# A change to a kernel

A Trainium2 kernel in Tile. Each change is traced through the code before it is run; then its result is given, and at the end why.

## The inputs

From the reference program:

~~~python
D_MODEL = 1024
BATCH = 1
SEQ = 128
DEPTH = 1
DEC_BATCH = 1
DEC_SEQ = 1024
PAST_LEN = 128
GRID_W = 64
N_ATT_HEADS = 8
DIFF_HEAD_DIM = 64
V_HEAD_DIM = 2 * DIFF_HEAD_DIM
QK_WIDTH = N_ATT_HEADS * 2 * DIFF_HEAD_DIM
D_ATT = N_ATT_HEADS * V_HEAD_DIM
D_LRU = 1024
N_LRU_BLOCKS = 8
LRU_BLOCK = D_LRU // N_LRU_BLOCKS
CONV_WIDTH = 4
LRU_C = 8.0
D_MIX = D_ATT + D_LRU
SPLITS = (QK_WIDTH, 2 * QK_WIDTH, 2 * QK_WIDTH + D_ATT, 2 * QK_WIDTH + 2 * D_ATT, 2 * QK_WIDTH + 2 * D_ATT + D_LRU)
D_IN_TOTAL = 2 * QK_WIDTH + 2 * D_ATT + 2 * D_LRU
ROPE_BASE = 10000.0
Q_BLOCK = 128
EPS = 1e-6
kernel_name = "hybrid_diffattn_rglru_prefix_step"
_drawn_inputs = setup_inputs
def setup_inputs(seed: int = 0) -> dict:
    key = jax.random.key(seed)
    ks = jax.random.split(key, 32)
    f32 = jnp.float32
    nrm = lambda k, s, sc: jax.random.normal(k, s, f32) * sc
    a0 = jax.random.uniform(ks[20], (DEPTH, 2, D_LRU), f32, 0.9, 0.999)
    s0 = a0 ** (1.0 / LRU_C)
    return {
        "x_prompt": nrm(ks[0], (BATCH, SEQ, D_MODEL), 1.0),
        "x_sample": nrm(ks[1], (DEC_BATCH, DEC_SEQ, D_MODEL), 1.0),
        "cache_k": nrm(ks[2], (DEC_BATCH, DEPTH, PAST_LEN, N_ATT_HEADS, 2 * DIFF_HEAD_DIM), 1.0),
        "cache_v": nrm(ks[3], (DEC_BATCH, DEPTH, PAST_LEN, N_ATT_HEADS, V_HEAD_DIM), 1.0),
        "state_lru": nrm(ks[4], (DEC_BATCH, DEPTH, 2, D_LRU), 0.5),
        "c": nrm(ks[5], (DEC_BATCH, D_MODEL), 1.0),
        "c_ctx": nrm(ks[6], (D_MODEL,), 1.0),
        "w_ada": nrm(ks[7], (DEPTH, D_MODEL, 3 * D_MODEL), 0.5 * D_MODEL ** -0.5),
        "b_ada": nrm(ks[8], (DEPTH, 3 * D_MODEL), 0.02),
        "g_pre": 1.0 + nrm(ks[9], (DEPTH, D_MODEL), 0.02),
        "w_in": nrm(ks[10], (DEPTH, D_MODEL, D_IN_TOTAL), D_MODEL ** -0.5),
        "lambda_q1": nrm(ks[11], (DEPTH, DIFF_HEAD_DIM), 0.1),
        "lambda_k1": nrm(ks[12], (DEPTH, DIFF_HEAD_DIM), 0.1),
        "lambda_q2": nrm(ks[13], (DEPTH, DIFF_HEAD_DIM), 0.1),
        "lambda_k2": nrm(ks[14], (DEPTH, DIFF_HEAD_DIM), 0.1),
        "g_subln": 1.0 + nrm(ks[15], (DEPTH, V_HEAD_DIM), 0.02),
        "conv_w": nrm(ks[16], (DEPTH, CONV_WIDTH, D_LRU), CONV_WIDTH ** -0.5),
        "conv_b": nrm(ks[17], (DEPTH, D_LRU), 0.02),
        "w_rgate": nrm(ks[18], (DEPTH, 2, N_LRU_BLOCKS, LRU_BLOCK, LRU_BLOCK), LRU_BLOCK ** -0.5),
        "b_rgate": nrm(ks[19], (DEPTH, 2, D_LRU), 0.02),
        "w_igate": nrm(ks[21], (DEPTH, 2, N_LRU_BLOCKS, LRU_BLOCK, LRU_BLOCK), LRU_BLOCK ** -0.5),
        "b_igate": nrm(ks[22], (DEPTH, 2, D_LRU), 0.02),
        "lru_lambda": jnp.log(s0) - jnp.log1p(-s0),
        "w_out": nrm(ks[23], (DEPTH, D_MIX, D_MODEL), D_MIX ** -0.5),
        "g_post": 1.0 + nrm(ks[24], (DEPTH, D_MODEL), 0.02),
    }
def setup_inputs(seed=0):
    import zlib
    import numpy as np
    out = dict(_drawn_inputs(seed))
    spreads = {}
    factors = {'cache_k': 8.0,
     'cache_v': 8.0,
     'state_lru': 3.653,
     'g_pre': 2.991,
     'lambda_q1': 3.533,
     'lambda_k1': 8.0,
     'lambda_q2': 8.0,
     'lambda_k2': 8.0,
     'g_subln': 26.343,
     'b_rgate': 8.0,
     'b_igate': 7.495,
     'g_post': 22.65}
    for name, (base, spread) in spreads.items():
        noise = np.random.default_rng([zlib.crc32(name.encode()), seed]).standard_normal(out[name].shape)
        drawn = base * np.exp(spread * noise) if base else spread * noise
        out[name] = __import__('jax').numpy.asarray(drawn.astype(out[name].dtype))
    for name, factor in factors.items():
        out[name] = (out[name] * factor).astype(out[name].dtype)
    return out
~~~

## The kernel

This version passes the check below. Parts that the changes do not touch are left out, as marked.

~~~python
from contextlib import ExitStack
import numpy as np
import concourse.bass as bass
import concourse.tile as tile
from concourse import mybir
from concourse._compat import with_exitstack
from concourse.masks import make_identity
F32 = mybir.dt.float32
F32R = mybir.dt.float32r
F16 = mybir.dt.float16
I32 = mybir.dt.int32
AF = mybir.ActivationFunctionType
ALU = mybir.AluOpType
AX = mybir.AxisListType
PSUM = bass.MemoryType.PSUM
DRAM = bass.MemoryType.DRAM
P = 128
D = 1024
KT = D // P
NH = 8
HD = 64
CTX = 128
LAT = 1024
T = CTX + LAT
CH = 384
NCH = T // CH
KEYS = CTX + LAT
NT = T // P
UW = 1158
# ... lines 30 to 32 left out
SC = 32.0
LAM_INIT = 0.2
GRID_W = 64
GROUPS = [(8, 9, 10, 11), (12, 13, 14, 15), (0, 1, 2, 3), (4, 5)]
AMONG = (1, 2, 3, 4, 5, 6)
LAG = 4
EVERY = 1
NTILES = NH * NT
BYPOOL = (0, 1, 2, 5)
SOLO = 5
BEGIN = {0: (4, 0), 1: (0, 4), 2: (4, 0), 3: (4, 4)}
SPANS = ((124, 4, 48), (72, 49, 71))
def wt(n):
    return {4: 1.3}.get(n % 9, 1.0)
def _granules():
    out = dict(BEGIN)
    for count, a, b in SPANS:
        done, phase = 0, 0
        for n in range(a, b + 1):
            left = count - done
            want = count * sum(wt(i) for i in range(a, n + 1)) / sum(wt(i) for i in range(a, b + 1)) - done
            first = 1 if phase == 3 else 0
            if n % 9 == 4 and n > 4:
                first = (4 - phase) % 4
                second = 3 if want > first + 1.5 else 0
            elif phase == 0:
                second = 3
            elif phase == 3:
# ... lines 61 to 64 left out
            if n == NTILES - 1:
                first, second = first + second, 0
# ... lines 67 to 77 left out
VEC_OFF = {}
# ... lines 79 to 84 left out
def hybrid_step_kernel(ctx: ExitStack, tc: tile.TileContext, io):
    nc = tc.nc
    V, S, G, PE = nc.vector, nc.scalar, nc.gpsimd, nc.tensor
    const = ctx.enter_context(tc.tile_pool(name="const", bufs=1))
    dr = ctx.enter_context(tc.tile_pool(name="dr", bufs=1, space=DRAM))
    def f(ap):
        return ap.bitcast(F32)
    def move(out, in_):
# ... lines 93 to 98 stand in the diff
        PE.matmul(out, lhsT=ll, rhs=rh, start=False, stop=stop)
    qs = [dr.tile([P, NT, 4, P], F16, name=f"qs{h}") for h in range(NH)]
    ks = dr.tile([P, NH, 2, T + CTX], F16, name="ks")
    vs = [dr.tile([P, 2, 2, 10, P], F16, name=f"vs{i}") for i in range(NH // 2)]
    sgs = [dr.tile([P, T], F32, name=f"sgs{h}") for h in range(NH)]
    mixg = [dr.tile([P, NT, len(g), 2, P] if i < 2 else [P, len(g), 2, T], F32R, name=f"mix{i}")
            for i, g in enumerate(GROUPS)]
    mix = {kt: mixg[i][:, :, j] if i < 2 else mixg[i][:, j] for i, g in enumerate(GROUPS) for j, kt in enumerate(g)}
    gate_d = dr.tile([2, D], F32, name="gate_d")
    ctx.enter_context(tc.manual_schedule())
    vec = const.tile([P, NVEC], F32, name="vec")
    nc.sync.dma_start(out=vec, in_=io["vecs"])
# ... lines 111 to 113 left out
    ident = const.tile([P, P], F32, name="ident")
    onesf = const.tile([P, P], F32, name="onesf")
    epsc = const.tile([P, 1], F32, name="epsc")
    G.memset(onesf, 1.0)
    G.memset(epsc, EPS)
    make_identity(nc, ident)
    epsh = const.tile([P, NH], F32, name="epsh")
    lam = const.tile([P, 1], F32, name="lam")
# ... lines 122 to 127 stand in the diff
    stout = const.tile([P, 16], F32, name="stout")
    sc1 = const.tile([P, 2, KT], F32, name="sc1")
    sh1 = const.tile([P, 2, KT], F32, name="sh1")
    cs = const.tile([P, KT, 2], F32, name="cs")
    picks = const.tile([P, 2, 2], F32, name="picks")
    pick = const.tile([P, 2, 2], F32R, name="pick")
    G.memset(picks, 0.0)
    for w in range(2):
        G.memset(picks[:, w, w:w + 1], 1.0)
    V.tensor_copy(out=pick, in_=picks)
    def newton(k, x, y, t):
        yi = y.bitcast(I32)
        if k == 1:
            V.tensor_scalar(out=yi, in0=x.bitcast(I32), scalar1=0x7FFFFFFF, scalar2=1, op0=ALU.bitwise_and,
                            op1=ALU.logical_shift_right)
        elif k == 2:
            V.tensor_scalar(out=yi, in0=yi, scalar1=-1, scalar2=0x5EF759DF, op0=ALU.mult, op1=ALU.add)
        elif k % 3 == 0:
            V.tensor_tensor(out=t, in0=y, in1=y, op=ALU.mult)
        elif k % 3 == 1:
            V.tensor_tensor(out=t, in0=t, in1=x, op=ALU.mult)
# ... lines 149 to 154 stand in the diff
    wo_raws = {}
    def load_wo(kt, half):
        if half and kt in (6, 7):
            if kt == 6:
                wo_raws["last"] = kp.tile([P, 2, 512], F32, tag="vt", name="wor67")
# ... lines 160 to 162 left out
        nc.sync.dma_start(out=wo_raws[kt, half], in_=io["w_out"][kt * P:(kt + 1) * P, half * 512:(half + 1) * 512])
    wos = {}
    def split_wo(kt, half, eng=G):
        wh = kp.tile([P, 512], F32R, tag="woh", name=f"woh{kt}_{half}", bufs=8)
        wl = kp.tile([P, 512], F32R, tag="wol", name=f"wol{kt}_{half}", bufs=8)
        S.copy(out=wh, in_=wo_raws[kt, half])
        split_lo(eng, wl, wo_raws[kt, half], wh)
# ... lines 170 to 174 left out
    def load_v(h):
        vts[h] = kp.tile([P, 2, 10, P], F16, tag="vt", name=f"vt{h}")
        nc.sync.dma_start(out=vts[h], in_=vs[h // 2][:, h % 2])
    def load_q(n):
        h, i = tiles[n]
        qts[h, i] = kp.tile([P, 4, P], F16, tag="qt", name=f"qt{h}_{i}", bufs=5)
# ... lines 181 to 185 left out
        move(out=lts[g, t].rearrange("p k s c -> p (k s) c"), in_=src.rearrange("p k s c -> p (k s) c"))
    with ExitStack() as pa:
        psa = pa.enter_context(tc.tile_pool(name="psa", bufs=1, space=PSUM))
        def big(name):
            return psa.tile([P, 3, 512], F32, tag="big", name=name)
# ... lines 191 to 198 stand in the diff
            order.append((20 + n // 2, n % 2))
            if n in AMONG:
                h = AMONG.index(n)
                order.append((12 + h // 2, h % 2))
            if n + 1 < NH:
                order.append((16 + (n + 1) // 2, (n + 1) % 2))
        for pr in range(4):
            order += [(b + pr, m) for b in ((0, 4, 8) if pr else (0, 8, 4)) for m in range(2)]
# ... lines 207 to 233 stand in the diff
        def tick():
# ... lines 235 to 267 stand in the diff
            V.tensor_tensor(out=cs, in0=cs, in1=cond, op=ALU.mult)
            V.tensor_scalar(out=gsub, in0=vcol("g_subln"), scalar1=LAM_INIT - 1.0, scalar2=None, op0=ALU.mult)
            def softplus():
                z, az, ez, s_, s2, pz = (sp.tile([P, 16], F32, name=f"sp{i}") for i in range(6))
                V.tensor_scalar(out=z, in0=vcol("lru_lambda"), scalar1=-1.0, scalar2=None, op0=ALU.mult)
                V.tensor_tensor(out=az, in0=z, in1=vcol("lru_lambda"), op=ALU.min)
                S.activation(out=ez, in_=az, func=AF.Exp)
                V.tensor_scalar(out=s_, in0=ez, scalar1=2.0, scalar2=None, op0=ALU.add)
                V.reciprocal(out=s_, in_=s_)
                V.tensor_tensor(out=s_, in0=s_, in1=ez, op=ALU.mult)
                V.tensor_tensor(out=s2, in0=s_, in1=s_, op=ALU.mult)
                V.memset(pz, 1.0 / 17.0)
                for n in range(15, 0, -2):
                    V.tensor_tensor(out=pz, in0=pz, in1=s2, op=ALU.mult)
                    V.tensor_scalar(out=pz, in0=pz, scalar1=1.0 / n, scalar2=None, op0=ALU.add)
                V.tensor_tensor(out=pz, in0=pz, in1=s_, op=ALU.mult)
                V.tensor_scalar(out=z, in0=z, scalar1=0.0, scalar2=None, op0=ALU.max)
                V.scalar_tensor_tensor(out=z, in0=pz, scalar=2.0, in1=z, op0=ALU.mult, op1=ALU.add)
                V.tensor_scalar(out=spn, in0=z, scalar1=-8.0, scalar2=None, op0=ALU.mult)
                V.tensor_scalar(out=spp, in0=z, scalar1=8.0, scalar2=None, op0=ALU.mult)
            softplus()
# ... lines 289 to 311 stand in the diff
                for i in range(4):
                    PE.transpose(t4[:, i], modr[half, part][:, i * P:(i + 1) * P], ident[0:2, 0:2])
                kk = part * 8 + half * 4
                V.tensor_tensor(out=modT[:, kk:kk + 4], in0=t4,
                                in1=vec[:, ba + kk:ba + kk + 4].unsqueeze(2).to_broadcast([P, 4, 2]), op=ALU.add)
            def scales(half):
                k0 = half * 4
                for w in range(2):
# ... lines 320 to 325 stand in the diff
            def modulate(k, eng=V, hi=S):
                for w, a, b in ((1, 0, CTX), (0, CTX, T)):
                    if eng is V:
                        V.tensor_scalar(out=xt[k][:, a:b], in0=xt[k][:, a:b], scalar1=sc1[:, w, k:k + 1],
                                        scalar2=sh1[:, w, k:k + 1], op0=ALU.mult, op1=ALU.add)
                    else:
                        S.activation(out=xt[k][:, a:b], in_=xt[k][:, a:b], func=AF.Identity, scale=sc1[:, w, k:k + 1],
                                     bias=sh1[:, w, k:k + 1])
                if hi is S:
                    S.copy(out=hTh[k], in_=xt[k])
# ... lines 336 to 410 stand in the diff
            lprod = lamv[:, 0::2, :]
            lsum = const.tile([P, 2], F32, name="lsum")
            nsc = const.tile([P, 1], F32, name="nsc")
            def use():
                V.tensor_tensor(out=lprod, in0=lamv[:, 0::2, :], in1=lamv[:, 1::2, :], op=ALU.mult)
                V.tensor_reduce(out=lsum, in_=lprod, axis=AX.X, op=ALU.add)
                S.activation(out=lsum, in_=lsum, func=AF.Exp)
                V.tensor_tensor(out=lam, in0=lsum[:, 0:1], in1=lsum[:, 1:2], op=ALU.subtract)
                V.tensor_scalar(out=lam, in0=lam, scalar1=LAM_INIT, scalar2=None, op0=ALU.add)
# ... lines 420 to 422 left out
                V.reciprocal(out=nsc, in_=nsc)
# ... lines 424 to 427 left out
        lp = lp_.enter_context(tc.tile_pool(name="lp", bufs=2, reuse_waits="tile"))
        cw0 = VEC_OFF["conv_w"][0]
        cb0 = VEC_OFF["conv_b"][0]
        xp = [lp.tile([P, UW + 3], F32, tag="xp", name=f"xp{i}") for i in range(2)]
        for t_ in xp:
            G.memset(t_[:, 0:1], 0.0)
            G.memset(t_[:, 129:131], 0.0)
# ... lines 435 to 445 stand in the diff
            u = lp.tile([P, UW], F32, tag="u", name=f"u{n}")
            V.tensor_scalar(out=u, in0=x_[:, 0:UW], scalar1=vec[:, cw0 + n:cw0 + n + 1],
                            scalar2=vec[:, cb0 + n:cb0 + n + 1], op0=ALU.mult, op1=ALU.add)
            for j in range(1, 4):
                V.scalar_tensor_tensor(out=u, in0=x_[:, j:j + UW], scalar=vec[:, cw0 + 8 * j + n:cw0 + 8 * j + n + 1],
                                       in1=u, op0=ALU.mult, op1=ALU.add)
            uh = lp.tile([P, UW], F32R, tag="uh", name=f"uh{n}", bufs=1)
            S.copy(out=uh, in_=u)
            blk[n] = {"u": u, "uh": uh}
        def load_gw(n):
            gw = lp.tile([P, 4, P], F32, tag="gw", name=f"gw{n}", bufs=1)
            nc.sync.dma_start(out=gw[:, 0:2], in_=io["w_rgate"][:, n].rearrange("d p c -> p d c"))
            nc.sync.dma_start(out=gw[:, 2:4], in_=io["w_igate"][:, n].rearrange("d p c -> p d c"))
            blk["gw", n] = gw
        def round_gw(n):
            gwh = lp.tile([P, 4, P], F32R, tag="gwh", name=f"gwh{n}", bufs=1)
# ... lines 462 to 471 left out
        def gate(n, d, kind):
# ... lines 473 to 478 left out
            b0 = VEC_OFF["b_igate" if kind else "b_rgate"][0] + 8 * d + n
# ... lines 480 to 504 left out
        def scan(n, d):
# ... lines 506 to 508 left out
            s0 = VEC_OFF["state_lru"][0] + sidx
            step = 1 if d == 0 else -1
            for b0, b1, init in ((0, CTX, 0.0), (ULAT, ULAT + LAT, vec[:, s0:s0 + 1])):
                V.tensor_tensor_scan(out=h_[:, b0:b1][:, ::step], data0=a_[:, b0:b1][:, ::step],
# ... lines 513 to 527 stand in the diff
        def mixed(n):
            sg, hf = blk[n]["sg"], blk[n]["w", 0]
            for a, b, o in ((0, CTX, 0), (CTX, T, ULAT - CTX)):
                V.tensor_tensor(out=sg[:, a:b], in0=sg[:, a:b], in1=hf[:, a + o:b + o], op=ALU.mult)
        def mix_split(n):
            sg = blk[n]["sg"]
            mh = lp.tile([P, T], F32R, tag="a", name=f"lmh{n}")
            ml = lp.tile([P, T], F32R, tag="a", name=f"lml{n}")
            V.tensor_copy(out=mh, in_=sg)
            split_lo(V, ml, sg, mh)
            blk[n]["mix"] = (mh, ml)
# ... lines 539 to 552 stand in the diff
                    blk["q0"] = lp.tile([P, T + CTX], F32, tag="u", name="qfq0")
                qk_chunk(0, 0, blk["q0"], j)
        def qk_chunk(which, h, t_, j):
# ... lines 556 to 563 stand in the diff
        for n in range(NH):
            p = n - 1
            round_gw(n)
            if p >= 0:
# ... lines 568 to 576 left out
                gated(p, 1)
            gaccs = []
            for j in range(NCH):
                acc = small(f"g{n}_{j}")
# ... lines 581 to 595 stand in the diff
            asg = None
            if n in AMONG:
                h = AMONG.index(n)
                haccs = []
                for j in range(NCH):
                    acc = small(f"ga{h}_{j}")
# ... lines 602 to 615 stand in the diff
            gate(n, 0, 0)
            next_chunk(n, 0)
            if p >= 0:
                mixed(p)
# ... lines 620 to 627 left out
        def finish_state():
            nc.sync.dma_start(out=io["o_state"], in_=stout)
# ... lines 630 to 639 left out
        cosT = lp.tile([P, LAT], F32, tag="uh", name="cosT", bufs=1)
# ... lines 641 to 652 left out
        def qk_block(which, h):
            name = f"{'qk'[which]}{h}"
            w_ = T + CTX if which else T
            first = (which, h) == (0, 0)
            t_ = blk["q0"] if first else lp.tile([P, T + CTX], F32, tag="u", name=f"qf{name}")
            unit = qksc[:, which, h:h + 1]
            d = {}
            def squares():
                d["sq"] = lp.tile([P, 1], F32, tag="qsq", name=f"sq{name}")
                junk = lp.tile([P, T + CTX], F32, tag="a", name=f"j{name}")
                S.activation(out=junk[:, :w_], in_=t_[:, :w_], func=AF.Square, accum_out=d["sq"])
            def context_keys():
                tp = small(f"ktp{h}")
                PE.transpose(tp[:, :P], t_[:, :CTX], ident)
                ko = lp.tile([P, P], F32, tag="ko", name=f"ko{h}")
                S.copy(out=ko, in_=tp[:, :P])
                nc.sync.dma_start(out=io["o_k"][:, h * P:(h + 1) * P], in_=ko)
# ... lines 670 to 683 stand in the diff
                rope(t_, name)
            def halves():
                d["hl"] = lp.tile([P, 2, T + CTX], F16, tag="w", name=f"hl{name}")
                hi, lo = (d["hl"][:, x, :w_] for x in range(2))
                S.activation(out=hi, in_=t_[:, :w_], func=AF.Copy, scale=unit)
                V.scalar_tensor_tensor(out=lo, in0=t_[:, :w_], scalar=unit, in1=hi, op0=ALU.mult, op1=ALU.subtract)
            def send():
                for part in range(2):
                    for mp in range(2):
                        half = d["hl"][64 * mp:64 * mp + 64, part]
                        if which:
                            r = 64 * (mp ^ part)
                            nc.sync.dma_start(out=ks[r:r + 64, h, mp], in_=half)
                        else:
                            for r in (slice(0, 64), slice(64, 128)):
                                nc.sync.dma_start(out=qs[h][r, :, 2 * part + mp],
# ... lines 700 to 716 left out
        def v_block(pr):
            vf = [lp.tile([P, 10, P], F32, tag="gs0", name=f"vf{pr}_{m}") for m in range(2)]
            vmx = lp.tile([P, 2, 10], F32, tag="vmx", name=f"vmx{pr}")
            for m in range(2):
                nc.sync.dma_start(out=vf[m][:, 9], in_=io["cache_v"][:, (2 * pr + m) * P:(2 * pr + m + 1) * P])
            def vmax(t):
                for m in range(2):
                    V.tensor_reduce(out=vmx[:, m, t:t + 1], in_=vf[m][:, t], axis=AX.X, op=ALU.max, apply_absolute_value=True)
            hi, lo = wts[place[8 + pr, 0] // 2]
            for t in range(NT):
                acc = small(f"v{pr}_{t}")
                a3 = acc[:, :2 * P].rearrange("p (m c) -> p m c", m=2)
                c = slice(t * P, (t + 1) * P)
# ... lines 730 to 742 stand in the diff
            V.tensor_reduce(out=vm, in_=vmx, axis=AX.X, op=ALU.max)
            vr = lp.tile([2, 1], F32, tag="vr", name=f"vr{pr}")
            vb = lp.tile([2, P], F32, tag="vb", name=f"vb{pr}")
            sgv = lp.tile([P, 2], F32, tag="sgv", name=f"sgv{pr}")
            def peak():
                tp = small(f"vmt{pr}")
                PE.transpose(tp[0:2, :P], vm, ident)
                V.tensor_reduce(out=vr, in_=tp[0:2, :P], axis=AX.X, op=ALU.max)
                V.tensor_scalar(out=vr, in0=vr, scalar1=2.0 ** -100, scalar2=None, op0=ALU.max)
                V.tensor_scalar(out=vr.bitcast(I32), in0=vr.bitcast(I32), scalar1=0x7F800000, scalar2=None,
                                op0=ALU.bitwise_and)
                V.reciprocal(out=vr, in_=vr)
                V.tensor_scalar(out=vb, in0=onesf[0:2], scalar1=vr, scalar2=VSC, op0=ALU.mult, op1=ALU.mult)
            def spread():
                tp = small(f"vmu{pr}")
# ... lines 758 to 778 left out
        def gate_step(i):
            half, k = divmod(i, KT)
            c = slice(half * 512, (half + 1) * 512)
            if k % 2 == 0:
                grow["raw"] = lp.tile([P, 2, 512], F32, tag="sg", name=f"gwa{i}")
                nc.sync.dma_start(out=grow["raw"], in_=io["w_ada"][k * P:(k + 2) * P, 2 * D + half * 512:2 * D + half * 512 + 512]
                                  .rearrange("(k p) c -> p k c", p=P))
            raw = grow["raw"][:, k % 2]
            def add():
# ... lines 788 to 794 left out
            def split(w):
                s_ = grow["sum"][w]
                both = grow["hl"] = lp.tile([P, 2, 512], F32R, tag="gw", name=f"ghl{half}{w}", bufs=1)
                S.copy(out=both[:, 0], in_=s_)
                split_lo(V, both[:, 1], s_, both[:, 0])
            def total(w):
                if w == 0:
                    grow["acc"] = small(f"gacc{half}")
                acc = grow["acc"]
# ... lines 804 to 806 left out
            def bias():
                acc = grow["acc"]
# ... lines 809 to 820 left out
        for i in range(2 * KT):
            after(20 + 3 * i, (lambda i=i: gate_step(i)))
        for pr in range(NH // 2):
            for m in range(2):
                qk_block(0, 2 * pr + m)
            if pr == 0:
                v_block(pr)
            for m in range(2):
                qk_block(1, 2 * pr + m)
            if pr:
                v_block(pr)
        def g_block(pool, h):
            gaccs = []
            for j in range(NCH):
                acc = small(f"ga{h}_{j}")
# ... lines 836 to 845 stand in the diff
            tick()
        lp_.close()
        kp = ctx.enter_context(tc.tile_pool(name="kp", bufs=2, side="right", reuse_waits="tile"))
        gp_ = pa.enter_context(tc.tile_pool(name="gp", bufs=1, reuse_waits="tile"))
# ... lines 850 to 856 left out
        after(2, lambda: [split_wo(kt, 0, V if kt % 2 else G) for kt in GROUPS[0][:2]])
        after(3, lambda: [split_wo(kt, 0, V if kt % 2 else G) for kt in GROUPS[0][2:]])
# ... lines 859 to 869 left out
    with ExitStack() as pb:
        psb = pb.enter_context(tc.tile_pool(name="psb", bufs=2, space=PSUM, reuse_waits="tile"))
        kb = pb.enter_context(tc.tile_pool(name="kb", bufs=1, reuse_waits="tile"))
# ... lines 873 to 876 left out
        def small(name, tag):
            return psb.tile([P, 512], F32, tag=tag, name=name, bufs=1)
# ... lines 879 to 897 left out
        def out_evac(po, first, t, half, shared=False):
# ... lines 899 to 918 left out
        def scores(n, mp, between=None):
# ... lines 920 to 927 left out
            total = d["sm"] if mp else kqs[h][:, i:i + 1]
# ... lines 929 to 931 left out
            unit = back[:, h:h + 1]
# ... lines 933 to 976 left out
        def pv(n):
# ... lines 978 to 983 left out
            acc = small(f"pv{n}", "pv")
# ... lines 985 to 996 left out
        def gates(h):
            heads[h]["sg"] = kb.tile([P, T], F32, tag="x2", name=f"sga{h}")
# ... lines 999 to 1010 left out
        def scale(h):
# ... lines 1012 to 1015 left out
        def turn_use(out, h, j):
            sg = heads[h]["sg"][:, j * CH:(j + 1) * CH].rearrange("p (i c) -> p i c", i=3)
            V.scalar_tensor_tensor(out=sg, in0=out, scalar=gsub, in1=sg, op0=ALU.mult, op1=ALU.mult)
        def store(h, eng, mo, c):
            sg = heads[h]["sg"][:, c]
# ... lines 1021 to 1171 left out
        def gate_rows():
# ... lines 1173 to 1175 left out
            gb["junk"] = kp.tile([P, D], F32, tag="vt", name="junk")
# ... lines 1177 to 1211 left out
        bank = {"i": 0}
        def whole_unit(t, half, ready=None):
# ... lines 1214 to 1220 left out
        def last_tile(t, before_):
# ... lines 1222 to 1227 left out
            for x, (half, a, b) in enumerate(pieces):
                po = small(f"last{x}", ("po", "pv")[x]) if x < 2 else big(f"last{x}")[:, 0]
                c = slice(half * 512 + a, half * 512 + b)
                acc = acc_o[t][:, c]
# ... lines 1232 to 1288 left out
def _rope_tables():
    half = HD // 2
    nf = half // 2
    inv = (np.float32(10000.0) ** (-np.arange(nf, dtype=np.float32) * np.float32(2.0) / np.float32(half))).astype(np.float32)
# ... lines 1293 to 1304 left out
def _layouts(inputs):
# ... lines 1306 to 1315 left out
    xT = np.concatenate([xp, xs], axis=0).T.reshape(KT, P, T).transpose(1, 0, 2)
# ... lines 1317 to 1334 left out
def kernel(**inputs):
# ... lines 1336 to 1340 left out
    arrays, io = {}, {}
    for name, arr in host.items():
        arrays[f"in_{name}_dram"] = arr
        io[name] = nc.dram_tensor(f"in_{name}_dram", arr.shape, mybir.dt.from_np(arr.dtype), kind="ExternalInput").ap()
    for name, shape in _OUTS:
        io[name] = nc.dram_tensor(f"out_{name}_dram", shape, F32, kind="ExternalOutput").ap()
# ... lines 1347 to 1353 left out
~~~

## The check

Each version is built for the chip and then run in the instruction-level simulator with its race detector on. The run must end, and the outputs must be finite and agree with the reference within bounds. A version can fail by a data race, a semaphore race, a deadlock, NaN or inf, wrong values, a read of memory that it has not written, or a refusal by the build. The simulator fills memory that was never written with NaN and refuses most reads of bytes that still belong to an earlier tile. Tile gives a tile its slot at its first write; tiles of one tag take their slots in the order in which the code first writes them, while other ready work may be reordered; a deadlock over slots is found when the kernel is built.

## Change 1, to the kernel above

~~~diff
--- before.py
+++ after.py
@@ -93,6 +93,8 @@
         nc.sync.dma_start(out=f(out), in_=f(in_))
     def split_lo(eng, lo, val, hi):
         eng.tensor_tensor(out=lo, in0=val, in1=f(hi), op=ALU.subtract)
+    def split_lo16(eng, lo, val, hi):
+        eng.tensor_tensor(out=lo, in0=val, in1=hi, op=ALU.subtract)
     def mm3(out, lh, ll, rh, rl, start, stop):
         PE.matmul(out, lhsT=lh, rhs=rh, start=start, stop=False)
         PE.matmul(out, lhsT=lh, rhs=rl, start=False, stop=False)
@@ -122,6 +124,10 @@
     lsig = const.tile([P, 1], F32, name="lsig")
     qksc = const.tile([P, 2, NH], F32, name="qksc")
     back = const.tile([P, NH], F32, name="back")
+    uh = const.tile([P, 2], F32, name="uh")
+    wsq = const.tile([P, 48], F32, name="wsq")
+    wunit = const.tile([P, 48], F32, name="wunit")
+    winv = const.tile([P, 48], F32, name="winv")
     gsub = const.tile([P, 1], F32, name="gsub")
     spn = const.tile([P, 16], F32, name="spn")
     spp = const.tile([P, 16], F32, name="spp")
@@ -149,6 +155,13 @@
         else:
             V.scalar_tensor_tensor(out=y, in0=t, scalar=1.5, in1=y, op0=ALU.add, op1=ALU.mult)
     NEWTON = range(1, 12)
+    def power_of_two(out, total):
+        V.tensor_scalar(out=out, in0=total, scalar1=2.0 ** -60, scalar2=None, op0=ALU.max)
+        bits = out.bitcast(I32)
+        V.tensor_scalar(out=bits, in0=bits, scalar1=0x7FFFFFFF, scalar2=1, op0=ALU.bitwise_and,
+                        op1=ALU.logical_shift_right)
+        V.tensor_scalar(out=bits, in0=bits, scalar1=-1, scalar2=0x663759DF, op0=ALU.mult, op1=ALU.add)
+        V.tensor_scalar(out=bits, in0=bits, scalar1=0x7F800000, scalar2=None, op0=ALU.bitwise_and)
     tiles = [(h, i) for h in range(NH - 1) for i in range(NT)] + [(NH - 1, i) for i in (3, 4, 5, 6, 7, 8, 1, 2, 0)]
     NTL = len(tiles)
     kts, vts, qts, ots, kqs, st = {}, {}, {}, {}, {}, {}
@@ -191,8 +204,8 @@
         def small(name):
             return psa.tile([P, 512], F32, tag="small", name=name, bufs=5)
         hp = pa.enter_context(tc.tile_pool(name="hp", bufs=1))
-        hTh = [hp.tile([P, T], F32R, name=f"hTh{k}") for k in range(KT)]
-        hTl = [hp.tile([P, T], F32R, name=f"hTl{k}") for k in range(KT)]
+        hTh = [hp.tile([P, T], F16, name=f"hTh{k}") for k in range(KT)]
+        hTl = [hp.tile([P, T], F16, name=f"hTl{k}") for k in range(KT)]
         wp = pa.enter_context(tc.tile_pool(name="wp", bufs=2))
         order = [(16, 0)]
         for n in range(NH):
@@ -207,27 +220,53 @@
         order += [(12 + h // 2, h % 2) for h in range(len(AMONG), NH)]
         place = {x: i for i, x in enumerate(order)}
         raws, wts = {}, {}
-        cnt = {"load": 0, "split": 0, "tick": 0}
+        cnt = {"load": 0, "square": 0, "unit": 0, "cast": 0, "tick": 0}
+        junk = wp.tile([P, KT, P], mybir.dt.bfloat16, name="wjunk", bufs=1)
         def w_load():
             i = cnt["load"]
             if i < len(order):
                 pair, m = order[i]
-                raws[i] = wp.tile([P, KT, P], F32, tag="wraw", name=f"wraw{i}", bufs=2)
+                raws[i] = wp.tile([P, KT, P], F32, tag="wraw", name=f"wraw{i}", bufs=4)
                 nc.sync.dma_start(out=raws[i], in_=io["w_in"][2 * pair + m])
                 cnt["load"] += 1
-        def w_split():
-            i = cnt["split"]
-            if i < len(order):
-                if i % 2 == 0:
-                    wts[i // 2] = tuple(wp.tile([P, 2, KT, P], F32R, tag=t, name=f"{t}{i // 2}") for t in ("whi", "wlo"))
-                hi, lo = wts[i // 2]
-                S.copy(out=hi[:, i % 2], in_=raws[i])
-                split_lo(G, lo[:, i % 2], raws[i], hi[:, i % 2])
-                cnt["split"] += 1
-                w_load()
-        def w_next(pair, m):
-            while cnt["split"] < min(len(order), place[pair, m] + 3):
-                w_split()
+        def w_square():
+            i = cnt["square"]
+            S.activation(out=junk, in_=raws[i], func=AF.Square, accum_out=wsq[:, i:i + 1])
+            cnt["square"] += 1
+        def w_unit(bank):
+            i = cnt["unit"]
+            total = bank[:, 400 + i:401 + i]
+            PE.matmul(total, lhsT=onesf, rhs=wsq[:, i:i + 1], start=True, stop=True)
+            power_of_two(wunit[:, i:i + 1], total)
+            cnt["unit"] += 1
+            return i
+        def w_back(i):
+            V.tensor_tensor(out=winv[:, i:i + 1], in0=wunit[:, i:i + 1], in1=uh[:, 0:1], op=ALU.mult)
+            V.reciprocal(out=winv[:, i:i + 1], in_=winv[:, i:i + 1])
+        def w_hi():
+            i = cnt["cast"]
+            if i % 2 == 0:
+                wts[i // 2] = tuple(wp.tile([P, 2, KT, P], F16, tag=t, name=f"{t}{i // 2}") for t in ("whi", "wlo"))
+            S.activation(out=wts[i // 2][0][:, i % 2], in_=raws[i], func=AF.Copy, scale=wunit[:, i:i + 1])
+            cnt["cast"] += 1
+            return i
+        def w_lo(i):
+            hi, lo = wts[i // 2]
+            V.scalar_tensor_tensor(out=lo[:, i % 2], in0=raws[i], scalar=wunit[:, i:i + 1], in1=hi[:, i % 2], op0=ALU.mult,
+                                   op1=ALU.subtract)
+            w_load()
+        def w_ahead(p, bank):
+            while cnt["cast"] < min(len(order), p + 3):
+                w_lo(w_hi())
+            while cnt["unit"] < min(len(order), p + 4):
+                w_back(w_unit(bank))
+            while cnt["square"] < min(len(order), p + 5):
+                w_square()
+        def w_next(pair, m, bank):
+            w_ahead(place[pair, m], bank)
+        def inv(pair, m):
+            i = place[pair, m]
+            return winv[:, i:i + 1]
         later = {}
         def after(d, fn):
             later.setdefault(cnt["tick"] + d, []).append(fn)
@@ -235,33 +274,33 @@
             cnt["tick"] += 1
             for fn in later.pop(cnt["tick"], []):
                 fn()
-        def chunk(acc, pair, m, j, k0=0, k1=KT):
+        def chunk(acc, pair, m, j, ks_=range(KT), first=True, end=True):
             i = place[pair, m]
             hi, lo = wts[i // 2]
             c = slice(j * CH, (j + 1) * CH)
-            for k in range(k0, k1):
-                mm3(acc[:, :CH], hi[:, i % 2, k], lo[:, i % 2, k], hTh[k][:, c], hTl[k][:, c], k == 0, k == KT - 1)
+            for k in ks_:
+                mm3(acc[:, :CH], hi[:, i % 2, k], lo[:, i % 2, k], hTh[k][:, c], hTl[k][:, c], first and k == ks_[0],
+                    end and k == ks_[-1])
         with ExitStack() as stp:
             sp = stp.enter_context(tc.tile_pool(name="sp", bufs=1))
             sw = stp.enter_context(tc.tile_pool(name="sw", bufs=2))
             wa, modr = {}, {}
-            def load_wa(half, part, b0=0, b1=4):
+            def load_wa(half, part, b):
                 c = part * D + half * 512
-                for b in range(b0, b1):
-                    raw = sw.tile([P, 2, 512], F32, tag="wa", name=f"wa{half}{part}{b}", bufs=8)
-                    nc.sync.dma_start(out=raw, in_=io["w_ada"][b * 256:(b + 1) * 256, c:c + 512]
-                                      .rearrange("(k p) c -> p k c", p=P))
-                    wa[half, part, b] = raw
-            load_wa(0, 1)
-            load_wa(0, 0, 0, 2)
+                raw = sw.tile([P, 2, 512], F32, tag="wa", name=f"wa{half}{part}{b}", bufs=8)
+                nc.sync.dma_start(out=raw, in_=io["w_ada"][b * 256:(b + 1) * 256, c:c + 512]
+                                  .rearrange("(k p) c -> p k c", p=P))
+                wa[half, part, b] = raw
             xt = [sp.tile([P, T], F32, name=f"xt{k}") for k in range(KT)]
-            for k in range(KT):
-                nc.sync.dma_start(out=xt[k], in_=io["xT"][:, k])
-            load_wa(0, 0, 2, 4)
-            w_load()
-            load_wa(1, 1)
-            load_wa(1, 0)
-            w_load()
+            what = {"A": (0, 1), "B": (0, 0), "C": (1, 1), "D": (1, 0)}
+            for x in "A0 A1 w A2 A3 D0 D1 x0 B0 x1 x2 B1 x3 x4 B2 x5 C0 x6 x7 D2 D3 B3 C1 C2 C3 w w w".split():
+                if x == "w":
+                    w_load()
+                elif x[0] == "x":
+                    k = int(x[1])
+                    nc.sync.dma_start(out=xt[k], in_=io["xT"][:, k])
+                else:
+                    load_wa(*what[x[0]], int(x[1]))
             ca, cb = VEC_OFF["cond"]
             cond = vec[:, ca:cb].rearrange("p (k w) -> p k w", w=2)
             S.activation(out=cs, in_=cond, func=AF.Sigmoid)
@@ -289,23 +328,36 @@
             ba = VEC_OFF["b_ada"][0]
             gp = vcol("g_pre")
             rb = big("rb")
-            modp = small("modp")
-            modps = {(0, 1): modp, (0, 0): modp, (1, 1): modp}
+            modps = {}
+            for x in "AB":
+                modps[what[x]] = small(f"modp{x}")
+            modps[1, 1], modps[1, 0] = modps[0, 1], modps[0, 0]
             ssq = small("ssq")
             modT = sp.tile([P, 16, 2], F32, name="modT")
             qsum = sp.tile([P, T], F32, name="qsum")
             xc = sp.tile([P, NT], F32, name="xc0")
             yc = sp.tile([P, NT], F32, name="yc0")
             tcol = sp.tile([P, NT], F32, name="tc0")
-            def mod(half, part, b0=0, b1=4):
-                modp = modps[half, part]
-                for b in range(b0, b1):
-                    raw = wa.pop((half, part, b))
-                    for i in range(2):
-                        PE.matmul(modp[0:2], lhsT=cs[:, 2 * b + i], rhs=raw[:, i], start=b == 0 and i == 0,
-                                  stop=b == 3 and i == 1)
+            def mod(half, part, b):
+                raw = wa.pop((half, part, b))
+                for i in range(2):
+                    PE.matmul(modps[half, part][0:2], lhsT=cs[:, 2 * b + i], rhs=raw[:, i], start=b == 0 and i == 0,
+                              stop=b == 3 and i == 1)
+            dsum = [sp.tile([P, 512], F32, name=f"dsum{w}") for w in range(2)]
+            def mod_add(half, part, b):
+                raw = wa.pop((half, part, b))
+                for i in range(2):
+                    for w, s_ in enumerate(dsum):
+                        if b == 0 and i == 0:
+                            V.tensor_scalar(out=s_, in0=raw[:, i], scalar1=cs[:, 0, w:w + 1], scalar2=None, op0=ALU.mult)
+                        else:
+                            V.scalar_tensor_tensor(out=s_, in0=raw[:, i], scalar=cs[:, 2 * b + i, w:w + 1], in1=s_,
+                                                   op0=ALU.mult, op1=ALU.add)
+            def mod_total(half, part):
+                for w in range(2):
+                    PE.matmul(modps[half, part][0:2], lhsT=picks[:, w], rhs=dsum[w], start=w == 0, stop=w == 1)
             def mod_rows(half, part):
-                rows = modr[half, part] = sw.tile([2, 512], F32, tag="rows", name=f"rows{half}{part}", bufs=1)
+                rows = modr[half, part] = sw.tile([2, 512], F32, tag="rows", name=f"rows{half}{part}", bufs=2)
                 S.copy(out=rows, in_=modps[half, part][0:2])
             def mod_turn(half, part):
                 t4 = ssq[:, 16:24].rearrange("p (i c) -> p i c", i=4)
@@ -320,6 +372,19 @@
                     V.scalar_tensor_tensor(out=sc1[:, w, k0:k0 + 4], in0=modT[:, 8 + k0:12 + k0, w], scalar=1.0,
                                            in1=gp[:, k0:k0 + 4], op0=ALU.add, op1=ALU.mult)
                     V.tensor_copy(out=sh1[:, w, k0:k0 + 4], in_=modT[:, k0:k0 + 4, w])
+            hsq = sp.tile([P, 2], F32, name="hsq")
+            hs2 = sp.tile([P, 2, 2, KT // 2], F32, name="hs2")
+            def bounds(half):
+                a, b = (x[:, :, half * 4:half * 4 + 4] for x in (sc1, sh1))
+                V.scalar_tensor_tensor(out=hs2[:, 0], in0=a, scalar=float(D), in1=a, op0=ALU.mult, op1=ALU.mult)
+                V.tensor_tensor(out=hs2[:, 1], in0=b, in1=b, op=ALU.mult)
+                V.tensor_reduce(out=hsq[:, half:half + 1], in_=hs2, axis=AX.XYZ, op=ALU.add)
+            def unit_h():
+                for half in range(2):
+                    PE.matmul(ssq[:, 40:41], lhsT=onesf, rhs=hsq[:, half:half + 1], start=half == 0, stop=half == 1)
+                power_of_two(uh[:, 0:1], ssq[:, 40:41])
+                for x in (sc1, sh1):
+                    V.tensor_scalar(out=x, in0=x, scalar1=uh[:, 0:1], scalar2=None, op0=ALU.mult)
             def normed(k):
                 V.tensor_tensor(out=xt[k].rearrange("p (j c) -> p j c", j=3), in0=xt[k].rearrange("p (j c) -> p j c", j=3),
                                 in1=rb[:, :, :CH], op=ALU.mult)
@@ -336,75 +401,82 @@
                 else:
                     V.tensor_copy(out=hTh[k], in_=xt[k])
             def h_lo(k):
-                split_lo(G if k in BYPOOL else V, hTl[k], xt[k], hTh[k])
+                split_lo16(V, hTl[k], xt[k], hTh[k])
             def sqsum(k):
                 sq = qsum if k == 0 else sw.tile([P, T], F32, tag="sq", name=f"sq{k}", bufs=2)
                 S.activation(out=sq, in_=xt[k], func=AF.Square)
                 if k:
                     V.tensor_tensor(out=qsum, in0=qsum, in1=sq, op=ALU.add)
-            mod(0, 1)
+            A, B, C, D_ = (what[x] for x in "ABCD")
+            for b in range(4):
+                mod(*A, b)
+            w_square()
+            w_unit(ssq)
+            w_lo(w_hi())
+            mod_rows(*A)
+            mod_turn(*A)
+            for b in range(2):
+                mod_add(*D_, b)
             for k in range(KT):
                 sqsum(k)
-                if k == 2:
-                    mod_rows(0, 1)
-            mod(0, 0, 0, 2)
-            mod_turn(0, 1)
-            mod(0, 0, 2, 4)
-            mod_rows(0, 0)
+            for b in range(3):
+                mod(*B, b)
+            mod_add(*D_, 2)
             for t in range(NT):
                 PE.matmul(ssq[:, t:t + 1], lhsT=qsum[:, t * P:(t + 1) * P], rhs=onesf[:, 0:1], start=True, stop=True)
             V.tensor_scalar(out=xc, in0=ssq[:, :NT], scalar1=-0.5 / D, scalar2=-0.5 * EPS, op0=ALU.mult, op1=ALU.add)
             for k in NEWTON:
                 newton(k, xc, yc, tcol)
-            mod(1, 1, 0, 1)
-            mod_turn(0, 0)
+            mod(*B, 3)
             for t in range(NT):
                 PE.matmul(rb[:, t // 3, (t % 3) * P:(t % 3 + 1) * P], lhsT=yc[:, t:t + 1].to_broadcast([P, P]), rhs=ident,
                           start=True, stop=True)
+            mod_rows(*B)
+            mod_add(*D_, 3)
+            mod(*C, 0)
+            mod_turn(*B)
             scales(0)
-            w_split()
-            mod(1, 1, 1, 4)
-            normed(0)
-            modulate(0)
-            normed(1)
-            modulate(1, S)
-            normed(2)
+            bounds(0)
+            mod(*C, 1)
+            mod_total(*D_)
+            mod_rows(*D_)
+            for k in range(4):
+                normed(k)
+            mod(*C, 2)
+            mod_turn(*D_)
+            mod(*C, 3)
+            w_square()
+            mod_rows(*C)
+            for k in range(4, 6):
+                normed(k)
+            w_unit(ssq)
+            mod_turn(*C)
+            scales(1)
+            bounds(1)
+            unit_h()
+            for k in range(6, KT):
+                normed(k)
+            one = w_hi()
+            accs = [small(f"x0_{j}") for j in range(NCH)]
+            ks_ = [0, 1, 7, 2, 3, 4, 5, 6]
+            modulate(0, hi=V)
             h_lo(0)
-            mod_rows(1, 1)
-            accs = [small(f"x0_{j}") for j in range(NCH)]
-            modps[1, 0] = accs[2]
-            mod(1, 0, 0, 2)
-            modulate(2)
+            for k in range(1, 7):
+                modulate(k, S)
+            w_back(0)
+            w_back(one)
             h_lo(1)
-            normed(3)
-            h_lo(2)
-            mod_turn(1, 1)
-            modulate(3, S)
-            normed(4)
-            mod(1, 0, 2, 4)
-            normed(5)
-            h_lo(3)
-            mod_rows(1, 0)
-            normed(6)
-            normed(7)
-            chunk(accs[0], 16, 0, 0, 0, 2)
-            mod_turn(1, 0)
-            scales(1)
-            chunk(accs[0], 16, 0, 0, 2, 4)
-            chunk(accs[1], 16, 0, 1, 0, 4)
-            chunk(accs[2], 16, 0, 2, 0, 4)
-            modulate(4, hi=V)
-            modulate(5, S)
-            h_lo(4)
-            h_lo(5)
-            modulate(6, hi=V)
-            modulate(7, S)
+            modulate(7, hi=V)
+            h_lo(7)
+            for k in range(2, 6):
+                h_lo(k)
+            w_lo(one)
             h_lo(6)
-            h_lo(7)
-            w_split()
-            for k in range(4, KT):
+            w_square()
+            for x, k in enumerate(ks_):
                 for j in range(NCH):
-                    chunk(accs[j], 16, 0, j, k, k + 1)
+                    chunk(accs[j], 16, 0, j, [k], x == 0, x == KT - 1)
+            w_ahead(0, ssq)
         def weight():
             lamv = lp.tile([P, 4, HD], F32, tag="lamv", name="lamv", bufs=1)
             nc.sync.dma_start(out=lamv, in_=io["lamv"].to_broadcast([P, 4, HD]))
@@ -435,11 +507,10 @@
             G.memset(t_[:, 1155:UW + 3], 0.0)
         def x_evac(n, j, acc):
             x_ = xp[n % 2]
-            if j == 0:
-                S.copy(out=x_[:, 1:1 + CTX], in_=acc[:, :CTX])
-                S.copy(out=x_[:, 131:131 + CH - CTX], in_=acc[:, CTX:CH])
-            else:
-                S.copy(out=x_[:, 131 + j * CH - CTX:131 + (j + 1) * CH - CTX], in_=acc[:, :CH])
+            unit = inv(16 + n // 2, n % 2)
+            a = j * CH - CTX
+            for o, b, c in ((1, 0, CTX), (131, CTX, CH)) if j == 0 else ((131 + a, 0, CH),):
+                S.activation(out=x_[:, o:o + c - b], in_=acc[:, b:c], func=AF.Copy, scale=unit)
         blk = {}
         def conv(n):
             x_ = xp[n % 2]
@@ -513,15 +584,16 @@
                                      data1=i_[:, b0:b1][:, ::step], initial=init, op0=ALU.mult, op1=ALU.add)
             e0 = CTX - 1 if d == 0 else 0
             V.tensor_copy(out=stout[:, sidx:sidx + 1], in_=h_[:, e0:e0 + 1])
-        def silu(pool, tag, name, accs):
+        def silu(pool, tag, name, accs, unit):
             sg = pool.tile([P, T], F32, tag=tag, name=name) if tag else pool
             for j in range(NCH):
-                S.activation(out=sg[:, j * CH:(j + 1) * CH], in_=accs[j][:, :CH], func=AF.Sigmoid)
+                S.activation(out=sg[:, j * CH:(j + 1) * CH], in_=accs[j][:, :CH], func=AF.Sigmoid, scale=unit)
             return sg
-        def silu_mult(sg, accs):
+        def silu_mult(sg, accs, unit):
             for j in range(NCH):
                 c = slice(j * CH, (j + 1) * CH)
-                V.tensor_tensor(out=sg[:, c], in0=accs[j][:, :CH], in1=sg[:, c], op=ALU.mult)
+                V.scalar_tensor_tensor(out=sg[:, c], in0=accs[j][:, :CH], scalar=unit, in1=sg[:, c], op0=ALU.mult,
+                                       op1=ALU.mult)
         def both(n):
             hf, hb = blk[n]["w", 0], blk[n]["w", 1]
             V.tensor_tensor(out=hf[:, :ULAT + LAT], in0=hf[:, :ULAT + LAT], in1=hb[:, :ULAT + LAT], op=ALU.add)
@@ -539,14 +611,14 @@
         def mix_send(n):
             for i, m in enumerate(blk.pop(n)["mix"]):
                 move(out=mix[KT + n][:, :, i], in_=m.rearrange("p (t c) -> p t c", t=NT))
-        def qk_evac(t_, which, j, acc):
-            S.activation(out=t_[:, j * CH:(j + 1) * CH], in_=acc[:, :CH], func=AF.Copy, scale=1.0 if which else HD ** -0.5)
+        def qk_evac(t_, which, h, j, acc):
+            S.activation(out=t_[:, j * CH:(j + 1) * CH], in_=acc[:, :CH], func=AF.Copy, scale=inv(4 * which + h // 2, h % 2))
         def next_chunk(n, j):
             if n + 1 < NH:
                 acc = small(f"x{n + 1}_{j}")
                 chunk(acc, 16 + (n + 1) // 2, (n + 1) % 2, j)
                 if j == 0:
-                    w_next(16 + (n + 1) // 2, (n + 1) % 2)
+                    w_next(16 + (n + 1) // 2, (n + 1) % 2, acc)
                 x_evac(n + 1, j, acc)
             else:
                 if j == 0:
@@ -556,8 +628,8 @@
             acc = small(f"{'qk'[which]}{h}_{j}")
             chunk(acc, 4 * which + h // 2, h % 2, j)
             if j == 0:
-                w_next(4 * which + h // 2, h % 2)
-            qk_evac(t_, which, j, acc)
+                w_next(4 * which + h // 2, h % 2, acc)
+            qk_evac(t_, which, h, j, acc)
         load_gw(0)
         for j in range(NCH):
             x_evac(0, j, accs[j])
@@ -581,15 +653,15 @@
                 chunk(acc, 20 + n // 2, n % 2, j)
                 gaccs.append(acc)
                 if j == 0:
-                    w_next(20 + n // 2, n % 2)
+                    w_next(20 + n // 2, n % 2, acc)
                     if n + 1 < NH:
                         load_gw(n + 1)
             if p >= 0:
                 roots(p)
-            sg = silu(lp, "sg", f"lsg{n}", gaccs)
+            sg = silu(lp, "sg", f"lsg{n}", gaccs, inv(20 + n // 2, n % 2))
             if p >= 0:
                 driven(p, 0)
-            silu_mult(sg, gaccs)
+            silu_mult(sg, gaccs, inv(20 + n // 2, n % 2))
             blk[n]["sg"] = sg
             if p >= 0:
                 scan(p, 0)
@@ -602,14 +674,14 @@
                     chunk(acc, 12 + h // 2, h % 2, j)
                     haccs.append(acc)
                     if j == 0:
-                        w_next(12 + h // 2, h % 2)
+                        w_next(12 + h // 2, h % 2, acc)
                 asg = lp.tile([P, T], F32, tag="sga", name=f"sg{h}", bufs=1)
-                silu(asg, None, None, haccs)
+                silu(asg, None, None, haccs, inv(12 + h // 2, h % 2))
             if p >= 0:
                 driven(p, 1)
                 scan(p, 1)
             if asg is not None:
-                silu_mult(asg, haccs)
+                silu_mult(asg, haccs, inv(12 + h // 2, h % 2))
                 nc.sync.dma_start(out=sgs[h], in_=asg)
             if p >= 0:
                 both(p)
@@ -670,14 +742,10 @@
             def power():
                 tp = small(f"un{name}")
                 PE.matmul(tp[:, 0:1], lhsT=onesf, rhs=d["sq"], start=True, stop=True)
-                V.tensor_scalar(out=unit, in0=tp[:, 0:1], scalar1=2.0 ** -60, scalar2=None, op0=ALU.max)
-                ui = unit.bitcast(I32)
-                V.tensor_scalar(out=ui, in0=ui, scalar1=0x7FFFFFFF, scalar2=1, op0=ALU.bitwise_and,
-                                op1=ALU.logical_shift_right)
-                V.tensor_scalar(out=ui, in0=ui, scalar1=-1, scalar2=0x663759DF, op0=ALU.mult, op1=ALU.add)
-                V.tensor_scalar(out=ui, in0=ui, scalar1=0x7F800000, scalar2=None, op0=ALU.bitwise_and)
+                power_of_two(unit, tp[:, 0:1])
                 if which:
-                    V.tensor_tensor(out=back[:, h:h + 1], in0=unit, in1=qksc[:, 0, h:h + 1], op=ALU.mult)
+                    V.scalar_tensor_tensor(out=back[:, h:h + 1], in0=unit, scalar=HD ** 0.5, in1=qksc[:, 0, h:h + 1],
+                                           op0=ALU.mult, op1=ALU.mult)
                     V.reciprocal(out=back[:, h:h + 1], in_=back[:, h:h + 1])
             def turned():
                 power()
@@ -730,13 +798,13 @@
                 for k in range(KT):
                     mm3(a3, hTh[k][:, c], hTl[k][:, c], hi[:, :, k], lo[:, :, k], k == 0, k == KT - 1)
                 for m in range(2):
-                    S.copy(out=vf[m][:, t], in_=acc[:, m * P:(m + 1) * P])
+                    S.activation(out=vf[m][:, t], in_=acc[:, m * P:(m + 1) * P], func=AF.Copy, scale=inv(8 + pr, m))
                 vmax(t)
                 if t == 0:
                     for m in range(2):
                         nc.sync.dma_start(out=io["o_v"][:, (2 * pr + m) * P:(2 * pr + m + 1) * P], in_=vf[m][:, 0])
                 if t in (0, 4):
-                    w_next(8 + pr, t // 4)
+                    w_next(8 + pr, t // 4, acc)
                 tick()
             vmax(9)
             vm = lp.tile([P, 2], F32, tag="vm", name=f"vm{pr}")
@@ -836,10 +904,10 @@
                 chunk(acc, 12 + h // 2, h % 2, j)
                 gaccs.append(acc)
                 if j == 0:
-                    w_next(12 + h // 2, h % 2)
+                    w_next(12 + h // 2, h % 2, acc)
                 tick()
-            sg = silu(pool, "sg", f"sg{h}", gaccs)
-            silu_mult(sg, gaccs)
+            sg = silu(pool, "sg", f"sg{h}", gaccs, inv(12 + h // 2, h % 2))
+            silu_mult(sg, gaccs, inv(12 + h // 2, h % 2))
             after(1, lambda: (nc.scalar if h == NH - 1 else nc.sync).dma_start(out=sgs[h], in_=sg))
         g_block(lp, len(AMONG))
         for _ in range(3):
~~~

### Trace

1. The diff by hunk.
- `split_lo16` is added: a subtract whose `hi` is not bitcast.
- New const tiles: `uh` [P,2], `wsq`, `wunit`, `winv`, each [P,48] F32.
- `power_of_two(out, total)` is added.
- `hTh`/`hTl` go from F32R to F16.
- Weight staging: tag `wraw` bufs 2 to 4, `wjunk` bf16, `whi`/`wlo` F16, and `w_square`, `w_unit`, `w_back`, `w_hi`, `w_lo`, `w_ahead`, `w_next(.., bank)`, `inv`.
- `chunk` takes a list `ks_` with `first`/`end`.
- `load_wa` takes one block at a time; a string sets the load order.
- PSUM `modpA`, `modpB` are shared by C and D; `mod_add`, `mod_total`, `dsum`; tag `rows` bufs 1 to 2.
- `bounds`, `unit_h` scale `sc1`/`sh1`.
- The prologue is reordered and ends in `w_ahead(0, ssq)`.
- Evacuations (`x_evac`, `silu`, `silu_mult`, `qk_evac`, v) multiply by `inv`; `back` gains `HD ** 0.5`.

2. Do the fp16 values stay in range? The constant 0x663759DF is the inverse-root constant with 14 added to the exponent, so the unit is about 2^14/sqrt(total), rounded down to a power of two. One weight tile has 131072 elements of variance 1/1024, total 128, giving a unit near 1024. Typical scaled weights are about 32, and no element can exceed the root of the total, so all stay near or below 2^14. For h, `bounds` sums D·sc1² + sh1². With g_pre near 3 the total is about 2e7 and the unit is about 2. Neither hi overflows, and lo carries the residual, about 22 bits in all.

3. Is the scaling undone? `w_back` computes `winv = 1/(wunit*uh)`, and each evacuation scales by `inv`. In `silu` both the sigmoid argument and the later product take the unit. The dropped q factor HD^-0.5 returns as HD^0.5 inside `back` before the reciprocal. The algebra holds.

4. Does the load order stall on tag `wa`, bufs 8? First writes run A0 A1 A2 A3 D0 D1 B0 B1, filling eight slots. B2 then waits for A0, C0 for A1, D2 for A2, D3 for A3, B3 for D0, C1 for D1, C2 for B0, C3 for B1. The consumers of those are `mod(*A, b)`, `mod_add(*D_, 0..1)` and `mod(*B, 0..1)`. None of them needs a later load. The cycle does not exist.

5. PSUM tag `small`, bufs 5: `modpA`, `modpB`, `ssq`, `x0_0`, `x0_1` take five slots. `x0_2` is the sixth and takes the slot of `modpB`, whose last reader is `mod_rows(*D_)`, coded before the accumulators. D writes `modpB` only in `mod_total`, after `mod_rows(*B)`. The groups sharing a bank follow one another.

6. Does `w_unit(bank)` harm an accumulator? It writes column 400+i with `start=True`, at most 447. Such a matmul clears has_written bits of the bank, not data, as the Trainium skill's "PSUM — Partial Sum Buffer" states. In `next_chunk` and `qk_chunk` the chunk is complete at that point, and only 384 columns hold data. The v block holds 256. No open group is cut.

7. SBUF space: `hTh`/`hTl` shrink by 16 × 2304 = 36864 bytes per partition. `whi`/`wlo` shrink by 4 × 4096 = 16384. Growth is 8192 for `wraw`, 2048 for `wjunk`, 4096 for `dsum` and under 3 KiB of small tiles. The sum falls.

8. Operands of mixed kind: `mm3` now receives F16 on both sides in chunk and v block. `scale=wunit[:, i:i + 1]` is a [P,1] operand on ScalarE, and the `scalar=` form is one on VectorE. `power_of_two` reads one PSUM input and writes SBUF. These are ordinary forms.

9. Who writes `wunit[:, i]` before `w_hi` reads it? The counters, by hand, in code order:
- After `mod(*A, b)`: `w_square()` square=1; `w_unit(ssq)` writes column 0, unit=1; `w_lo(w_hi())` casts tile 0, cast=1.
- After `mod(*C, 3)`: `w_square()` square=2.
- After `normed(4..5)`: `w_unit(ssq)` writes column 1, unit=2.
- `one = w_hi()` casts tile 1, cast=2, returns 1.
- `w_back(0)` and `w_back(one)` fill `winv` columns 0 and 1, after `unit_h`.
- Before the chunks: `w_square()` square=3.
So the state entering `w_ahead(0, ssq)` is square=3, unit=2, cast=2.

10. `w_ahead(0, ssq)` runs its loops in this order: `while cnt["cast"] < min(len(order), p + 3)`, then the unit loop, then the square loop. With p=0 the first bound is 3 and cast is 2, so `w_lo(w_hi())` executes with i=2. `w_hi` issues `scale=wunit[:, 2:3]`. Only `power_of_two(wunit[:, i:i + 1], total)` in `w_unit` writes this column, and unit 2 is reached in the second loop, after the cast. No memset of `wunit` is printed among the changed lines, and the tile is new in this diff, in pool const, bufs 1.

11. Could another order save it? The read precedes the write in code, so tracking orders the later write behind the read; no dependency makes the cast wait for the unit. `w_lo(2)` repeats the read as its `scalar`.

12. Steady state for comparison: after `w_ahead(p)`, cast=p+3, unit=p+4, square=p+5. At p+1 the cast index p+3 has its unit. Entering p=0 would therefore need unit=3, and the prologue supplies only 2. The miss concerns tile 2 alone: `raws[2]`, order entry (16,1), the x branch of block 1.

13. Consequence: column 2 of `wunit` holds the unwritten fill, NaN. The cast of tile 2 reads it, and its products would be NaN through block 1. The read itself comes first.

14. Remaining places: the `uh` local of `conv` is a separate Python name and does not touch the const tile, and `junk` inside `squares` is local as well. `raws` has four loads up front, and each `w_lo` releases a slot before `w_load` fills the next.

15. Weighing: scaling, banks, slots and space close. One fault is certain on every schedule: `w_hi` for tile 2 reads `wunit[:, 2:3]` before `w_unit` ever writes it. The forecast is a read of memory never written, met at the end of the prologue; reported differently, it would surface as NaN in the fp16 weights.

Verdict before the run: it reads memory that it has not written, or goes out of bounds (chance of passing: 4 in 100).

### Result

The version read memory that it had not written, or went out of bounds.

~~~text
RuntimeError: Attempt to read data for sbuf tensor wunit_106 (id: 17) accessed memory that's uninitialized
~~~

## Trying a fix

Steps 9, 10 and 12 found it: `wunit_106` is `wunit`, column 2 unwritten. The same slip follows in `wsq`: square enters as 3, so `w_unit` reads column 3 before its square. The prologue must supply unit 3 and square 4, keeping `w_ahead`'s staging.

~~~diff
--- before.py
+++ after.py
@@ -477,4 +477,6 @@
                 for j in range(NCH):
                     chunk(accs[j], 16, 0, j, [k], x == 0, x == KT - 1)
+            w_back(w_unit(ssq))
+            w_square()
             w_ahead(0, ssq)
         def weight():
~~~

The counters now enter `w_ahead(0, ssq)` as square 4, unit 3, cast 2, so cast 2, unit 3 and square 4 each read a column or tile already produced. `raws[3]` is among the four early loads, and `raws[4]` was requested by the first `w_lo`. No space is added. The remaining risk is a fault in the reordered prologue or fp16 staging that the early stop hid. Chance of passing: 85 in 100.

The patched version passed the check.

The run confirms that one more unit and one more square at the handover suffice in the simulator; the patched version was not run on a chip. The patch cures both reads by producing the missing values. It was tried as one hunk, so the run does not prove that the `w_square()` line is needed; that rests on the counts. It gives up no part of the change, and the printed code shows no further place to mend.

## Why change 1 failed

The rule that decides the case is the check's refusal of bytes never written, and it applies to two columns here. In `w_ahead` each stage reads what the stage before it produced, but the loops run cast, unit, square. Each stage's first trip therefore needs its input from before the call. For p=0 that means unit 3 and square 4 at entry.

Before the change `w_split` cast and subtracted without any computed unit, so these lines had no such column to read.

A chip would be harmed (not run). Tile 2 would be cast with leftover bytes, while `winv` column 2 would be derived from the unit written later, so the scaling would not cancel. The unit of tile 3 would come from a leftover total, and its fp16 range would no longer be assured.

The trace in hindsight. The forecast was right. Steps 9 and 10 decided it, by counting square 3, unit 2, cast 2 against the cast bound of 3.

Step 12 is false in "The miss concerns tile 2 alone". The unit loop runs to 4, and its trip i=3 multiplies by `wsq[:, i:i + 1]`, column 3, while only columns 0 to 2 have been squared; `w_square` for 3 comes in the last loop. "One fault is certain" in step 15 inherits this miscount: there are two.

The failing run shows only the first report, an uninitialized read of `wunit`. The patched version's pass shows that the scaling, slots and space closed in steps 2 to 7 hold in the simulator.

To carry over. When a prologue hands over to a staged look-ahead driven by counters, compare every counter at the handover with the steady state that the first call assumes, and check each stage's input column, not only the first one missing.
